# A change to a kernel

A Trainium2 kernel in Tile. Each change is traced through the code before it is run; then its result is given, and at the end why.

## The inputs

From the reference program:

~~~python
D_MODEL = 1024
BATCH = 1
SEQ = 1024
DEPTH = 2
CHUNK = 64
SB_HEADS = 8
SB_HEAD_DIM = D_MODEL // 16
SB_WIDTH = SB_HEADS * SB_HEAD_DIM
SB_BLOCK = 128
HG_HEAD_DIM = D_MODEL // 8
HG_HEADS = 4
HG_WIDTH = HG_HEADS * HG_HEAD_DIM
HG_CHUNK = CHUNK // 4
MIX_WIDTH = SB_WIDTH + HG_WIDTH
IN_WIDTH = 3 * SB_WIDTH + 4 * HG_WIDTH
SPLIT_POINTS = (SB_WIDTH, 2 * SB_WIDTH, 3 * SB_WIDTH,
                3 * SB_WIDTH + HG_WIDTH, 3 * SB_WIDTH + 2 * HG_WIDTH,
                3 * SB_WIDTH + 3 * HG_WIDTH)
CONV_WIDTH = 31
D_FF = 4 * D_MODEL
N_AB = (DEPTH + 1) // 2
N_CONV = DEPTH // 2
RMS_EPS = 1e-6
LN_EPS = 1e-5
kernel_name = "hybrid_stickbreak_hgrn2_conformer_trunk"
_first_inputs = setup_inputs
_narrow_inputs = setup_inputs
~~~

The reference program's inputs, by name, type and shape:

~~~text
x: float32 [1, 1024, 1024]
norm_mix_g: float32 [2, 1024]
norm_ffn_g: float32 [2, 1024]
w_in_ab: float32 [1, 1024, 3584]
w_out_ab: float32 [1, 1024, 1024]
hg_lb_logits: float32 [3, 512]
hg_norm_g: float32 [1, 4, 128]
conv_w_glu: float32 [1, 1024, 2048]
conv_b_glu: float32 [1, 2048]
conv_w_dw: float32 [1, 31, 1024]
conv_b_dw: float32 [1, 1024]
conv_ln_g: float32 [1, 1024]
conv_ln_b: float32 [1, 1024]
conv_w_pw: float32 [1, 1024, 1024]
conv_b_pw: float32 [1, 1024]
w_ff1: float32 [2, 1024, 4096]
w_ff2: float32 [2, 4096, 1024]
final_norm_g: float32 [1024]
~~~

## The kernel

This version passes the check below.

~~~python
from contextlib import ExitStack
import concourse.bass as bass
import concourse.tile as tile
from concourse import mybir
from concourse.masks import make_identity
from concourse._compat import with_exitstack
F32 = mybir.dt.float32
F32R = mybir.dt.float32r
BF16 = mybir.dt.bfloat16
AF = mybir.ActivationFunctionType
ALU = mybir.AluOpType
PSUM = bass.MemoryType.PSUM
P = 128
D = 1024
T = 1024
H = 512
KT = D // P
FT = 32
NTAP = 31
HALO = NTAP - 1
TOKENS = (
    "v0a B S qk1a qk0a f0a q0a g0a i0a i0b v0b qk0b q0b qk1b g0b f0b qk2a qk2b v1a v1b qk3a f1a q1b "
    "q1a qk3b i1b f1b i1a g1b g1a qk4a qk4b v2a v2b f2a q2a qk5a qk5b i2a f3a q3a g2a i3a g3a qk7a "
    "f2b qk6a v3a L4 q2b L0 i2b L5 g2b L1 qk6b L2 X qk7b L6 v3b L7 p5 p2 p0 p3 p4 p1 p6 p7 L3 "
    "o5 o2 o0 o3 o4 o1 o6 o7 q3b N i3b "
    "f3b g3b m m m m m m m m m m m m m m m m ")
A_SPANS = [
    (4, 7, 9.5, 12.5), (3, 8, 13, 13.2), (17, 18, 18, 20), (18.5, 21, 24, 29.5), (31, 33, 33.5, 37),
    (35.5, 37.5, 37.5, 41.9), (46.5, 49, 55, 63), (48.5, 52, 67, 76)
]
G_SPANS = [
    (4.5, 8), (14, 19), (22, 28), (26, 32), (34.5, 40), (54, 60), (39, 43), (69, 79)
]
GF = 8
XW = 2
Z_PANELS = (2, 3)
PRIO, SPRIO = 400, 800
V_MIX, V_FFN, V_LB, V_HGN = 0, 16, 32, 44
V_BGLU, V_DW, V_BDW, V_LNG, V_LNB, V_BPW, V_FIN = 48, 64, 312, 320, 328, 336, 344
NV = 352
@with_exitstack
def kernel_body(
    ctx: ExitStack,
    tc: tile.TileContext,
    xT: bass.AP,
    vecs: bass.AP,
    w_in: bass.AP,
    w_out: bass.AP,
    w_glu: bass.AP,
    w_pw: bass.AP,
    w_ff1: bass.AP,
    w_ff2: bass.AP,
    out: bass.AP,
):
    nc = tc.nc
    PE, ACT, DVE, POOL = nc.tensor, nc.scalar, nc.vector, nc.gpsimd
    const = ctx.enter_context(tc.tile_pool(name="const", bufs=1))
    wp = ctx.enter_context(tc.tile_pool(name="wp", bufs=3))
    up = ctx.enter_context(tc.tile_pool(name="up", bufs=16))
    hx = ctx.enter_context(tc.tile_pool(name="hx", bufs=2 * KT))
    tp = ctx.enter_context(tc.tile_pool(name="tp", bufs=2))
    pm = ctx.enter_context(tc.tile_pool(name="pm", bufs=2, space=PSUM))
    vec = const.tile([P, NV], F32, name="vec")
    nc.scalar.dma_start(vec[:, :V_BGLU], vecs[:, :V_BGLU])
    ones = const.tile([P, 2], F32, name="ones")
    DVE.memset(ones, 1.0)
    nhalf = const.tile([P, 4], F32, name="nhalf")
    POOL.memset(nhalf, -0.5)
    one = tp.tile([P, H], F32, tag="sq", name="one")[:, :P]
    make_identity(nc, one)
    identr = const.tile([P, P], F32R, name="identr")
    ACT.activation(identr, one, AF.Copy)
    ident = identr.bitcast(F32)
    onesr = const.tile([P, P], F32R, name="onesr")
    DVE.memset(onesr.bitcast(F32), 1.0)
    const.tile([P, 96], F32, name="align")
    o_dram = [tc.dram_tile([P, T], F32, name=f"o_dram{i}") for i in range(KT)]
    def panel(src, n, hl=None):
        raw = wp.tile([P, KT * P], F32, tag="wraw", name="wraw", bufs=2)
        to = raw[:, :n]
        nc.sync.dma_start(to if len(src.shape) == 2 else to.rearrange("p (g c) -> p g c", g=src.shape[1]), src)
        if hl is None:
            t = wp.tile([P, 2, KT * P], F32R, tag="whl", name="whl")
            hl = t[:, 0], t[:, 1]
        hi, lo = hl
        with tc.high_priority(offset=PRIO):
            ACT.activation(hi[:, :n], raw[:, :n], AF.Copy)
            DVE.tensor_tensor(lo[:, :n], raw[:, :n], hi[:, :n].bitcast(F32), ALU.subtract)
        return hi, lo
    def gemm(ps, hl, mov, koff=0, start=True, stop=True):
        n = len(mov)
        whi, wlo = hl
        for k in range(n):
            c = slice((k + koff) * P, (k + koff + 1) * P)
            hi, lo = mov[k]
            PE.matmul(ps, whi[:, c], hi, start=start and k == 0, stop=False)
            PE.matmul(ps, whi[:, c], lo, start=False, stop=False)
            PE.matmul(ps, wlo[:, c], hi, start=False, stop=stop and k == n - 1)
    def stats(pool, tag, src, count, eps, dst, wide=False):
        keep = isinstance(dst, int)
        n = (dst if keep else dst.shape[-1]) // P
        with tc.high_priority(offset=SPRIO):
            ps = pool.tile([P, H], F32, tag=tag, name="st")
            if wide:
                src = [y for x in src for y in split2(x)]
            by = onesr if wide else ones
            for c, i in [(c, i) for i in range(len(src)) for c in range(n)] if keep else \
                    [(c, i) for c in range(n) for i in range(len(src))]:
                PE.matmul(ps[:, 2 * c:2 * c + 2], src[i][:, c * P:(c + 1) * P], by[:, 0:2],
                          start=i == 0 and (c == 0 or not keep), stop=i == len(src) - 1, skip_group_check=True)
            m = tp.tile([P, 4], F32, tag="st_m", name="st_m")[:, :n]
            DVE.tensor_scalar(m, ps[:, 0:2 * n:2], 1.0 / count, eps, ALU.mult, ALU.add)
            r = tp.tile([P, 4], F32, tag="st_r", name="st_r")[:, :n]
            POOL.tensor_tensor(r, m, nhalf[:, :n], ALU.pow)
            t = tp.tile([P, 4], F32, tag="st_t", name="st_t")[:, :n]
            DVE.tensor_tensor(t, r, r, ALU.mult)
            DVE.scalar_tensor_tensor(t, t, -0.5, m, ALU.mult, ALU.mult)
            DVE.scalar_tensor_tensor(r, t, 1.5, r, ALU.add, ALU.mult)
            if keep:
                pb = pool.tile([P, H], F32, tag=tag, name="stb")
                for c in range(n):
                    PE.matmul(pb[:, c * P:(c + 1) * P], r[:, c:c + 1].broadcast_to([P, P]), ident,
                              start=True, stop=True, skip_group_check=True)
                return pb[:, :n * P]
            rr = tp.tile([P, 2, 4], F32R, tag="st_rr", name="st_rr")[:, :, :n]
            DVE.tensor_copy(rr[:, 0], r)
            DVE.tensor_tensor(rr[:, 1], r, rr[:, 0].bitcast(F32), ALU.subtract)
            pb = pool.tile([P, H], F32, tag=tag, name="stb")
            if wide:
                for i in range(2):
                    d = tp.tile([P, H], F32R, tag="sq", name="diag").rearrange("p (c q) -> p c q", c=4)[:, :n]
                    if i:
                        for c in range(n):
                            ACT.activation(d[:, c], ident, AF.Copy, scale=rr[:, i, c:c + 1].bitcast(F32))
                    else:
                        DVE.tensor_tensor(d, ident.unsqueeze(1).broadcast_to([P, n, P]),
                                          rr[:, i].bitcast(F32).unsqueeze(2).broadcast_to([P, n, P]), ALU.mult)
                    PE.matmul(pb[:, :n * P], onesr, d.rearrange("p c q -> p (c q)"), start=i == 0, stop=i == 1)
            else:
                for c in range(n):
                    for i in range(2):
                        PE.matmul(pb[:, c * P:(c + 1) * P], rr[:, i, c:c + 1].broadcast_to([P, P]), identr,
                                  start=i == 0, stop=i == 1, skip_group_check=True)
            ACT.activation(dst, pb[:, :n * P], AF.Copy)
    def split2(x):
        hi, lo = [tp.tile([P, H], F32R, tag="sq", name=f"s{i}")[:, :x.shape[-1]] for i in range(2)]
        ACT.activation(hi, x, AF.Copy)
        DVE.tensor_tensor(lo, x, hi.bitcast(F32), ALU.subtract)
        return [hi, lo]
    def colsum_sq(src, w=H, order=range(KT), two=False):
        acc = tp.tile([P, H], F32, tag="acc", name="acc", bufs=1)[:, :w]
        for i, k in enumerate(order):
            x = src(k)
            if i == 0:
                ACT.activation(acc, x, AF.Square)
            else:
                sq = tp.tile([P, H], F32, tag="sq", name="sq")[:, :w]
                ACT.activation(sq, x, AF.Square)
                if not two or i < KT - 1:
                    DVE.tensor_tensor(acc, acc, sq, ALU.add)
        return [acc, sq] if two else [acc]
    def split(t, x):
        ACT.activation(t[:, 0], x, AF.Copy)
        DVE.tensor_tensor(t[:, 1], x, t[:, 0].bitcast(F32), ALU.subtract)
    def utile(name):
        return up.tile([P, 2, H], F32R, tag="u", name=name)
    def parts(ts):
        return [(t[:, 0], t[:, 1]) for t in ts]
    def htile(name):
        return hx.tile([P, H], F32, tag="hx", name=name)
    def scaled(src, gcol, r):
        us = []
        for k in range(KT):
            t = tp.tile([P, H], F32, tag="sq", name="un")
            DVE.scalar_tensor_tensor(t, src(k), vec[:, gcol + k:gcol + k + 1], r, ALU.mult, ALU.mult)
            us.append(utile("u"))
            split(us[k], t)
        return parts(us)
    s1 = ctx.enter_context(ExitStack())
    tp.tile([P, 64], F32, tag="align", name="align", bufs=1)
    wk = s1.enter_context(tc.tile_pool(name="wk", bufs=1))
    for tag, n, bufs, dt in (("rm0", H, 1, F32), ("raw", H, 2, F32), ("ot", H, 2, F32), ("vn", T, 1, F32),
                             ("kd", T, 3, F32R), ("qs", H, 3, F32R), ("vh0", H, 2, F32R), ("vh1", H, 1, F32R),
                             ("ke", T, 3, F32), ("wt", T, 2, F32R), ("kn", H, 1, F32)):
        wk.tile([P, n], dt, tag=tag, name=tag, bufs=bufs)
    kl = [wk.tile([P, T], F32R, name=f"kl{h}") for h in range(2)]
    pz = s1.enter_context(tc.tile_pool(name="pz", bufs=2, space=PSUM))
    N_QK, N_V, N_F, N_Q, N_I, N_G = 0, 8, 12, 16, 20, 24
    wl = []
    def w_panel(n):
        for m, hl in wl:
            if m == n:
                return hl
        hl = panel(w_in[n], D)
        wl.append((n, hl))
        if len(wl) > 2:
            wl.pop(0)
        return hl
    xs = [[htile("xk") for _ in range(KT)] for _ in range(2)]
    def x_in(hf, k0=0):
        for k in range(k0, KT):
            nc.sync.dma_start(xs[hf][k], xT[:, k, hf * H:(hf + 1) * H])
            if hf == 0 and k == XW:
                w_panel(N_QK)
    raw = wp.tile([P, KT * P], F32, tag="wraw", name="wraw", bufs=2)
    t = wp.tile([P, 2, KT * P], F32R, tag="whl", name="whl")
    for i in range(2):
        c = slice(i * D // 2, (i + 1) * D // 2)
        nc.sync.dma_start(raw[:, c], w_in[N_V][:, c])
        with tc.high_priority(offset=PRIO):
            ACT.activation(t[:, 0, c], raw[:, c], AF.Copy)
            DVE.tensor_tensor(t[:, 1, c], raw[:, c], t[:, 0, c].bitcast(F32), ALU.subtract)
        if i == 0:
            nc.sync.dma_start(xs[0][0], xT[:, 0, 0:H])
    wl.append((N_V, (t[:, 0], t[:, 1])))
    x_in(0, 1)
    nc.sync.dma_start(vec[:, V_BGLU:], vecs[:, V_BGLU:])
    us = []
    for k in range(KT):
        us.append(utile("u"))
        g = vec[:, V_MIX + k:V_MIX + k + 1]
        with tc.high_priority(offset=PRIO):
            ACT.activation(us[k][:, 0], xs[0][k], AF.Copy, scale=g)
            DVE.scalar_tensor_tensor(us[k][:, 1], xs[0][k], g, us[k][:, 0].bitcast(F32), ALU.mult, ALU.subtract)
    u0 = [parts(us), None]
    rm0 = wk.tile([P, H], F32, tag="rm0", name="rm0")
    with tc.high_priority(offset=PRIO):
        stats(pz, "tr", colsum_sq(lambda k: xs[0][k], order=(7, 0, 1, 2, 3, 4, 5, 6), two=True), D, 1e-6, rm0)
    def norm1():
        rm1 = wk.tile([P, H], F32, tag="ot", name="rm1", bufs=2)
        stats(pz, "tr", colsum_sq(lambda k: xs[1][k], two=True), D, 1e-6, rm1)
        u0[1] = scaled(lambda k: xs[1][k], V_MIX, rm1)
    lg = vec[:, V_LB:V_LB + 12].rearrange("p (r h) -> p r h", r=3)
    lb = const.tile([P, 4], F32, name="lb")
    lbc = const.tile([P, 4], F32, name="lbc")
    mx = wk.tile([P, 4], F32, tag="tot", name="lbmx")
    ex = wk.tile([P, 3, 4], F32, tag="rtot", name="lbex")
    DVE.tensor_tensor(mx, lg[:, 0], lg[:, 1], ALU.max)
    DVE.tensor_tensor(mx, mx, lg[:, 2], ALU.max)
    for r in range(3):
        DVE.tensor_tensor(ex[:, r], lg[:, r], mx, ALU.subtract)
    ACT.activation(ex, ex, AF.Exp)
    DVE.tensor_tensor(mx, ex[:, 0], ex[:, 1], ALU.add)
    DVE.tensor_tensor(mx, mx, ex[:, 2], ALU.add)
    DVE.reciprocal(mx, mx)
    DVE.tensor_tensor(lb, ex[:, 0], mx, ALU.mult)
    DVE.tensor_scalar(lbc, lb, -1.0, 1.0, ALU.mult, ALU.add)
    cmask = wk.tile([P, P], BF16, name="cmask")
    POOL.memset(cmask, 1.0)
    POOL.affine_select(cmask, cmask, pattern=[[1, P]], compare_op=ALU.is_ge, fill=0.0,
                       base=0, channel_multiplier=-1)
    cm = cmask.rearrange("p (b s) -> p b s", s=32)
    POOL.affine_select(cm, cm, pattern=[[-32, 4], [0, 32]], compare_op=ALU.is_ge,
                       fill=0.0, base=0, channel_multiplier=1)
    done, begun = set(), []
    def proj(n, hf, turn=False):
        if len(begun) in Z_PANELS:
            ps = pz.tile([P, H], F32, tag="z", name="mmz")
        else:
            ps = pm.tile([P, H], F32, tag="mm", name="mm")
        begun.append(n)
        gemm(ps, w_panel(n), u0[hf])
        if hf and not turn:
            return ps
        raw = wk.tile([P, H], F32, tag="raw", name="raw", bufs=2)
        with tc.high_priority(offset=PRIO):
            if hf:
                ACT.activation(raw, ps, AF.Copy)
            else:
                DVE.tensor_tensor(raw, ps, rm0, ALU.mult)
            if turn:
                if turn is not True:
                    raw = turn(raw)
                for c in range(4):
                    PE.transpose(ps[:, c * P:(c + 1) * P], raw[:, c * P:(c + 1) * P], ident)
                return ps.rearrange("p (c f) -> p c f", c=4)
        return raw
    POOL.memset(kl[0][64:128].bitcast(F32), 0.0)
    POOL.memset(kl[1][0:64].bitcast(F32), 0.0)
    qs, kd, vn, vh, vl, vx = {}, {}, {}, {}, {}, {}
    def v_proj(pr, hf):
        if hf == 0:
            vn[pr] = wk.tile([P, KT, P], F32, tag="vn", name="vn")
            vl[pr] = wk.tile([P, KT], F32, tag="vl", name="vl", bufs=2)
            vx[pr] = wk.tile([P, KT], F32, tag="vx", name="vx", bufs=2)
        def differ(v):
            dv = wk.tile([P, H], F32, tag="raw", name="dv", bufs=2)
            DVE.tensor_tensor(dv[:, 1:], v[:, :-1], v[:, 1:], ALU.subtract)
            if hf == 0:
                DVE.tensor_scalar(dv[:, 0:1], v[:, 0:1], -1.0, None, ALU.mult)
            else:
                DVE.tensor_tensor(dv[:, 0:1], vl[pr][:, 3:4], v[:, 0:1], ALU.subtract)
            DVE.tensor_copy(vl[pr][:, 4 * hf:4 * hf + 4], v[:, P - 1::P])
            for a, b in ((slice(0, 64), slice(64, 128)), (slice(64, 128), slice(0, 64))):
                DVE.tensor_copy(vx[pr][a, 4 * hf:4 * hf + 4], v[b, P - 1::P])
            return dv
        pt = proj(N_V + pr, hf, turn=differ)
        with tc.high_priority(offset=PRIO):
            ACT.activation(vn[pr][:, 4 * hf:4 * hf + 4], pt, AF.Copy)
    def qk_proj(hd, hf):
        assert hd < 2 or (hd // 2 - 1, 1, hd % 2) in done
        if hf == 0:
            kd[hd] = wk.tile([P, T], F32R, tag="kd", name="kd", bufs=3)
        qs[hd, hf] = wk.tile([P, H], F32R, tag="qs", name="qs", bufs=3)
        a, b = (slice(0, 64), slice(64, 128)) if hd % 2 == 0 else (slice(64, 128), slice(0, 64))
        tk = slice(hf * H, (hf + 1) * H)
        ps = proj(N_QK + hd, hf)
        with tc.high_priority(offset=PRIO):
            ACT.activation(kd[hd][b, tk], ps[b], AF.Copy)
            ACT.activation(qs[hd, hf][a], ps[a], AF.Copy)
            DVE.tensor_tensor(kl[hd % 2][a, tk], ps[b], kd[hd][b, tk].bitcast(F32), ALU.subtract)
            DVE.tensor_tensor(qs[hd, hf][b], ps[a], qs[hd, hf][a].bitcast(F32), ALU.subtract)
        nc.gpsimd.dma_start(kd[hd][a, tk], kd[hd][b, tk])
    def v_split(hd, hf):
        h = hd % 2
        t = wk.tile([P, 4, P], F32R, tag=f"vh{hf}", name="vh", bufs=2 - hf)
        hi, lo = t[:, :, 64 * h:64 * h + 64], t[:, :, 64 - 64 * h:128 - 64 * h]
        src = vn[hd // 2][:, 4 * hf:4 * hf + 4, 64 * h:64 * h + 64]
        ACT.activation(hi, src, AF.Copy)
        DVE.tensor_tensor(lo, src, hi.bitcast(F32), ALU.subtract)
        vh[hd, hf] = t
    def attn(hd, hf):
        rows = slice(0, 64) if hd % 2 == 0 else slice(64, 128)
        other = slice(64, 128) if hd % 2 == 0 else slice(0, 64)
        live = {}
        def weights(i):
            nk = (i + 1) * P
            ke = wk.tile([P, T], F32, tag="ke", name="ke", bufs=3)
            q = slice((i % 4) * P, (i % 4 + 1) * P)
            for c0 in range(0, nk, H):
                w = min(H, nk - c0)
                z = pz.tile([P, H], F32, tag="z", name="z")
                PE.matmul(z[:, :w], qs[hd, hf][:, q], kd[hd][:, c0:c0 + w], start=True, stop=False)
                PE.matmul(z[:, :w], qs[hd, hf][:, q], kl[hd % 2][:, c0:c0 + w], start=False, stop=True)
                ACT.activation(ke[:, c0:c0 + w], z[:, :w], AF.Sigmoid, scale=-0.125)
            POOL.affine_select(ke[:, nk - P:nk], ke[:, nk - P:nk], pattern=[[-1, P]], compare_op=ALU.is_gt,
                               fill=1.0, base=0, channel_multiplier=1)
            kr = ke[:, 0:nk][:, ::-1]
            DVE.tensor_tensor_scan(kr, kr, kr, 1.0, ALU.mult, ALU.min)
            live[i] = ke
        def apply(g, nb, b0):
            qo = g * 256
            i0 = 4 * hf + 2 * g
            pt = pz.tile([P, H], F32, tag="tr", name="wtr")
            pairs = [(0, 0), (0, 1), (1, 0), (1, 1)]
            last = b0 == nb - 2
            if last:
                pairs.remove((1, 0))
            for x, (b, i) in enumerate(pairs):
                PE.transpose(pt[:, x * P:(x + 1) * P],
                             live[i0 + i][:, (b0 + b) * P:(b0 + b + 1) * P], ident)
            n = len(pairs) * P
            wt = wk.tile([P, 2, H], F32R, tag="wt", name="wt", bufs=2)
            ACT.activation(wt[:, 0, :n], pt[:, :n], AF.Copy)
            DVE.tensor_tensor(wt[:, 1, :n], pt[:, :n], wt[:, 0, :n].bitcast(F32), ALU.subtract)
            def mul(b, part, start, stop):
                o = P if last and b == 1 else 0
                PE.matmul(live["av"][:, qo + o:qo + 256], vh[hd, (b0 + b) // 4][:, (b0 + b) % 4, :],
                          wt[:, part, b * 256:b * 256 + 256 - o],
                          start=start, stop=stop, skip_group_check=not (start or stop))
            mul(0, 0, last, False)
            mul(1, 0, False, False)
            mul(1, 1, False, False)
            mul(0, 1, False, b0 == 0)
        def begin():
            v_split(hd, hf)
            live["av"] = pz.tile([P, H], F32, tag="av", name="av")
        def end():
            ot = wk.tile([P, H], F32, tag="ot", name="ot", bufs=2)
            for c in range(4):
                cc = slice(c * P, (c + 1) * P)
                ACT.activation(ot[rows, cc], live["av"][other, cc], AF.Identity,
                               bias=vx[hd // 2][other, 4 * hf + c:4 * hf + c + 1])
            DVE.tensor_tensor(ot[rows], live["av"][rows], ot[rows], ALU.add)
            done.add((hd // 2, hf, hd % 2))
            nc.scalar.dma_start(o_dram[hd // 2][rows, hf * H:(hf + 1) * H], ot[rows])
        steps = [begin]
        for g in range(2):
            i0 = 4 * hf + 2 * g
            steps += [lambda i=i0: weights(i), lambda i=i0 + 1: weights(i)]
            steps += [lambda g=g, nb=i0 + 2, b0=b0: apply(g, nb, b0) for b0 in range(i0, -1, -2)]
        return steps + [end]
    two = lambda t: t.rearrange("p (b two) -> p b two", two=2)
    bc = lambda t, n, s: t.unsqueeze(2).broadcast_to([P, n, s])
    hin, carry = {}, {}
    def hg_proj(hd, what, hf):
        n = {"f": N_F, "q": N_Q, "i": N_I, "g": N_G}[what] + hd
        src = proj(n, hf, turn=what == "i")
        t = htile("h" + what)
        with tc.high_priority(offset=PRIO):
            if what == "f":
                ACT.activation(t, src, AF.Sigmoid)
                ACT.activation(t, t, AF.Identity, scale=lbc[:, hd:hd + 1], bias=lb[:, hd:hd + 1])
            elif what == "q":
                ACT.activation(t, src, AF.Copy)
            elif what == "i":
                t = t.rearrange("p (c v) -> p c v", c=4)
                ACT.activation(t, src, AF.Copy)
            elif what == "g":
                ACT.activation(t, src, AF.Sigmoid)
                DVE.tensor_tensor(t, t, src, ALU.mult)
        hin[hd, what, hf] = t
    def hg(hd, hf, dst):
        L = {}
        def gates():
            ff, qd = hin[hd, "f", hf], hin[hd, "q", hf]
            pp = L["pp"] = htile("hp")
            b16 = lambda t: t.rearrange("p (b s) -> p b s", s=16)
            POOL.memset(pp, 0.0)
            DVE.tensor_copy(b16(pp)[:, :, 0], b16(ff)[:, :, 0])
            DVE.memset(b16(ff)[:, :, 0], 0.0)
            DVE.tensor_tensor_scan(pp, ff, pp, 1.0, ALU.mult, ALU.add)
            tot = wk.tile([P, 32], F32, tag="tot", name="tot")
            DVE.tensor_copy(tot, b16(pp)[:, :, 15])
            rr = wk.tile([P, H], F32, tag="kn", name="rest")
            POOL.memset(rr, 0.0)
            POOL.memset(b16(rr)[:, :, 15], 1.0)
            back = rr[:, 0:H - 1][:, ::-1]
            DVE.tensor_tensor_scan(back, ff[:, 1:H][:, ::-1], back, 1.0, ALU.mult, ALU.add)
            DVE.tensor_tensor(qd, qd, pp, ALU.mult)
            DVE.tensor_copy(b16(ff)[:, :, 0], b16(pp)[:, :, 0])
            ACT.activation(ff, ff, AF.Copy, scale=-1.0, bias=1.0)
            L["rtot"] = wk.tile([P, 32], F32, tag="rtot", name="rtot")
            DVE.reciprocal(L["rtot"], tot)
            DVE.tensor_tensor(ff, ff, rr, ALU.mult)
            L["tots"] = [tot]
            for lv in range(3):
                n = 16 >> lv
                x = wk.tile([P, n], F32, tag=f"tot{n}", name="tots")
                DVE.tensor_tensor(x, two(L["tots"][-1])[:, :, 0], two(L["tots"][-1])[:, :, 1], ALU.mult)
                L["tots"].append(x)
        def scores(s=None):
            ff, qd = hin[hd, "f", hf], hin[hd, "q", hf]
            z = pz.tile([P, 4, P], F32, tag="z", name="zs")
            for c in range(4):
                cc = slice(c * P, (c + 1) * P)
                to, q = z[:, c], qd[:, cc]
                if s is not None:
                    to = to[:, :P // 2]
                    q = q.rearrange("p (b two s) -> p b two s", two=2, s=s)[:, :, 1]
                PE.matmul(to, ff[:, cc], q, start=True, stop=True, skip_group_check=True)
            return z
        def level0():
            ff, qd, tot = hin[hd, "f", hf], hin[hd, "q", hf], L["tots"][0]
            b32 = lambda t: t.rearrange("p (b two s) -> p b two s", two=2, s=16)
            rtot = two(L["rtot"])
            DVE.tensor_tensor(b32(qd)[:, :, 0], b32(qd)[:, :, 0], bc(rtot[:, :, 0], 16, 16), ALU.mult)
            DVE.tensor_tensor(b32(ff)[:, :, 1], b32(ff)[:, :, 1], bc(rtot[:, :, 1], 16, 16), ALU.mult)
            L["sT"] = L["pp"].rearrange("p (c q) -> p c q", c=4)
            z = scores()
            DVE.tensor_tensor(L["sT"], z, cmask.unsqueeze(1).broadcast_to([P, 4, P]), ALU.mult)
            w32 = lambda t: t.rearrange("p (b s) -> p b s", s=32)
            DVE.tensor_tensor(w32(qd), w32(qd), bc(two(tot)[:, :, 0], 16, 32), ALU.mult)
            DVE.tensor_tensor(w32(ff), w32(ff), bc(two(tot)[:, :, 1], 16, 32), ALU.mult)
        def level(lv):
            ff, qd, sT = hin[hd, "f", hf], hin[hd, "q", hf], L["sT"]
            s = 16 << lv
            z = scores(s)
            for b in range(0, P, 2 * s):
                ACT.activation(sT[b:b + s, :, b + s:b + 2 * s], z[b:b + s, :, b // 2:b // 2 + s], AF.Copy)
            nb = H // (2 * s)
            qv = qd.rearrange("p (b two s) -> p b two s", two=2, s=s)
            kv = ff.rearrange("p (b two s) -> p b two s", two=2, s=s)
            tv = two(L["tots"][lv])
            DVE.tensor_tensor(qv[:, :, 1], qv[:, :, 1], bc(tv[:, :, 0], nb, s), ALU.mult)
            DVE.tensor_tensor(kv[:, :, 0], kv[:, :, 0], bc(tv[:, :, 1], nb, s), ALU.mult)
        def state():
            ff, iv = hin[hd, "f", hf], hin[hd, "i", hf]
            pt = pz.tile([P, 4, P], F32, tag="tr", name="ktr")
            for c in range(4):
                PE.transpose(pt[:, c], ff[:, c * P:(c + 1) * P], ident)
            kn = wk.tile([P, H], F32, tag="kn", name="kn").rearrange("p (c d) -> p c d", c=4)
            ACT.activation(kn, pt, AF.Copy)
            n = 4 if hf == 0 else 3
            kv = pz.tile([P, 4, P], F32, tag="tr", name="kv")
            for c in range(n):
                PE.matmul(kv[:, c], kn[:, c], iv[:, c], start=True, stop=True, skip_group_check=True)
            before = [carry[hd] if hf else None]
            st = tp.tile([P, H], F32, tag="sq", name="state").rearrange("p (c v) -> p c v", c=4)
            for c in range(n):
                if c == 3:
                    carry[hd] = new = wk.tile([P, P], F32, tag=f"carry{hd % 2}", name="carry")
                else:
                    new = st[:, c]
                if before[-1] is None:
                    DVE.tensor_copy(new, kv[:, c])
                else:
                    DVE.scalar_tensor_tensor(new, before[-1], L["tots"][3][:, c:c + 1], kv[:, c],
                                             ALU.mult, ALU.add)
                before.append(new)
            L["before"] = before
        def output():
            qd, iv, before = hin[hd, "q", hf], hin[hd, "i", hf], L["before"]
            av = pz.tile([P, 4, P], F32, tag="av", name="ho")
            for c in range(4):
                PE.matmul(av[:, c], iv[:, c], L["sT"][:, c], start=True, stop=before[c] is None)
                if before[c] is not None:
                    PE.matmul(av[:, c], before[c], qd[:, c * P:(c + 1) * P], start=False, stop=True)
            L["av"] = av.rearrange("p c q -> p (c q)")
            sq = tp.tile([P, H], F32, tag="sq", name="hsq")
            ACT.activation(sq, L["av"], AF.Square)
            L["rh"] = wk.tile([P, H], F32, tag="ot", name="hrh", bufs=2)
            stats(pz, "tr", [sq], P, 1e-6, L["rh"])
        def finish():
            rh = L["rh"]
            DVE.scalar_tensor_tensor(rh, L["av"], vec[:, V_HGN + hd:V_HGN + hd + 1], rh, ALU.mult, ALU.mult)
            DVE.tensor_tensor(rh, rh, hin[hd, "g", hf], ALU.mult)
            dst(rh)
        return [gates, level0, lambda: level(1), lambda: level(2), state, output, finish]
    def spread(*spans):
        todo = [(a + (b - a) * (i + 0.5) / len(x), j, i) for j, (x, a, b) in enumerate(spans)
                for i in range(len(x))]
        for _, j, i in sorted(todo):
            spans[j][0][i]()
    ht = [[None] * KT, [None] * KT]
    def hs(hf):
        return lambda k: ht[hf][k]
    def o_out(k, hf):
        def put(t):
            done.add((k, hf))
            nc.scalar.dma_start(o_dram[k][:, hf * H:(hf + 1) * H], t)
        return put
    def load_o(hf, k):
        assert all(d in done for d in ([(k, hf)] if k > 3 else [(k, hf, 0), (k, hf, 1)])), (hf, k)
        raw = tp.tile([P, H], F32, tag="acc", name="oraw", bufs=1)
        nc.scalar.dma_start(raw, o_dram[k][:, hf * H:(hf + 1) * H])
        ou[hf, k] = utile("ou")
        split(ou[hf, k], raw)
    def project(w, u, hf, bias=None, ns=range(KT), part=None):
        for n in ns:
            if part is None:
                hl = panel(w[n], D)
            else:
                c = slice(part.start * P, part.stop * P)
                hl = panel(w[n].rearrange("p (g c) -> p g c", g=2)[:, :, c], 2 * (c.stop - c.start))
            ps = pm.tile([P, H], F32, tag="mm", name="mm")
            gemm(ps, hl, u)
            d = hs(hf)(n)
            done.add(("o", n))
            with tc.high_priority(offset=PRIO):
                if bias is None:
                    DVE.tensor_tensor(d, d, ps, ALU.add)
                else:
                    DVE.scalar_tensor_tensor(d, ps, vec[:, bias + n:bias + n + 1], d, ALU.add, ALU.add)
    ou = {}
    def load_x(hf):
        for n in range(KT):
            ht[hf][n] = htile("ht")
            nc.scalar.dma_start(ht[hf][n], xT[:, n, hf * H:(hf + 1) * H])
    late = []
    def mm():
        return late[3].tile([P, H], F32, tag="mm2", name="mm2", bufs=4) if late else \
            pm.tile([P, H], F32, tag="mm", name="mm")
    def norm(hf, gcol):
        acc = colsum_sq(hs(hf))
        if late:
            r = rt()
            stats(late[3], "st", acc, D, 1e-6, r, wide=True)
        else:
            r = wk.tile([P, H], F32, tag="rm0", name="rbc0")
            stats(pz, "tr", acc, D, 1e-6, r)
        return scaled(hs(hf), gcol, r)
    def rt():
        return late[0].tile([P, H], F32, tag="rbc", name="rbc", bufs=2)
    def mlp_norm(layer, hf):
        return norm(hf, V_FFN + 8 * layer)
    def mlp(layer, hf, u, last=None):
        held = {}
        w2 = lambda n, hl=None: panel(w_ff2[layer, n, :, f0 * P:(f0 + GF) * P], GF * P, hl)
        for f0 in range(0, FT, GF):
            hid = []
            for f in range(f0, f0 + GF):
                hl = panel(w_ff1[layer, f], D)
                ps = mm()
                gemm(ps, hl, u)
                with tc.high_priority(offset=PRIO):
                    if late:
                        t = late[0].tile([P, H], F32, tag="relu", name="relu")
                        hh = late[1].tile([P, 2, H], F32R, tag="hid", name="hid")
                        s = late[0].tile([P, H], F32, tag="sqr", name="sqr")
                    else:
                        t = wk.tile([P, H], F32, tag="raw", name="relu", bufs=2)
                        hh = utile("hid")
                        s = wk.tile([P, H], F32, tag="raw", name="sqr", bufs=2)
                    ACT.activation(t, ps, AF.Relu)
                    ACT.activation(hh[:, 0], t, AF.Square)
                    ACT.activation(s, t, AF.Square)
                    DVE.tensor_tensor(hh[:, 1], s, hh[:, 0].bitcast(F32), ALU.subtract)
                hid.append(hh)
                if last is not None and f >= FT - 4:
                    n = f - FT + 4
                    held[n] = [utile("w2").rearrange("p a b -> p (a b)") for _ in range(2)]
                    w2(n, held[n])
                yield
            if last is not None and f0 == FT - GF:
                break
            for n in range(KT):
                hl = w2(n)
                ps = mm()
                gemm(ps, hl, parts(hid))
                d = hs(hf)(n)
                with tc.high_priority(offset=PRIO):
                    DVE.tensor_tensor(d, d, ps, ALU.add)
                yield
        if last is None:
            return
        for q in range(2):
            tk = slice(q * H // 2, (q + 1) * H // 2)
            order = (7, 6, 5, 0, 1, 2, 3, 4) if q else range(KT)
            for n in order:
                if n > 3 and (q == 0 or n == 4):
                    held[n] = w2(n)
                ps = mm()[:, :H // 2]
                gemm(ps, held[n], [(hi[:, tk], lo[:, tk]) for hi, lo in parts(hid)])
                d = hs(hf)(n)[:, tk]
                with tc.high_priority(offset=PRIO):
                    DVE.tensor_tensor(d, d, ps, ALU.add)
                yield
            last(tk, order)
    ms = []
    def ou_parts(hf, ks=range(KT)):
        return parts([ou[hf, k] for k in ks])
    O_PARTS = {"p": ((0, 1, 2, 4, 5, 6), slice(0, 3)), "o": ((3, 7), slice(3, 4))}
    def first_norm():
        assert all(("o", n) in done for n in range(KT))
        ms.append(mlp(0, 0, mlp_norm(0, 0)))
    gemms = []
    place = 0
    for name in TOKENS.split():
        f, n = name[0], name[1:]
        if f == "L":
            step = lambda k=int(n): load_o(0, k)
        elif f == "X":
            step = lambda: load_x(0)
        elif f == "B":
            step = lambda: x_in(1)
        elif f == "S":
            step = norm1
        elif f == "N":
            step = first_norm
        elif f == "m":
            step = lambda: next(ms[0])
        elif f in O_PARTS:
            step = lambda n=int(n), ks=O_PARTS[f][0], p=O_PARTS[f][1]: \
                project(w_out, ou_parts(0, ks), 0, ns=[n], part=p)
        else:
            f, n, hf = name[:-2], int(name[-2]), "ab".index(name[-1])
            if f == "v":
                step = lambda n=n, hf=hf: v_proj(n, hf)
            elif f == "qk":
                step = lambda n=n, hf=hf: qk_proj(n, hf)
            else:
                step = lambda f=f, n=n, hf=hf: hg_proj(n, f, hf)
        gemms.append(([step], place, place + 1))
        place += 0 if f in "LXNBS" else len(O_PARTS[f][0]) / KT if f in O_PARTS else 1
    spans = gemms
    for hd, (a, b, c, d) in enumerate(A_SPANS):
        spans += [(attn(hd, 0), a, b), (attn(hd, 1), c, d)]
    for n, (a, b) in enumerate(G_SPANS):
        spans.append((hg(n // 2, n % 2, o_out(4 + n // 2, n % 2)), a, b))
    spread(*spans)
    s1.close()
    tq = ctx.enter_context(tc.tile_pool(name="tq", bufs=2))
    hid_p = ctx.enter_context(tc.tile_pool(name="hid", bufs=9))
    cv = ctx.enter_context(tc.tile_pool(name="cv", bufs=1))
    pm2 = ctx.enter_context(tc.tile_pool(name="pm2", bufs=1, space=PSUM))
    late += [tq, hid_p, cv, pm2]
    halo = cv.tile([P, KT, HALO], F32, name="halo")
    def glu(hf, u, c):
        hl = panel(w_glu[KT + c], D)
        pg = pm.tile([P, H], F32, tag="mm", name="pg")
        gemm(pg, hl, u)
        hl = panel(w_glu[c], D)
        pa = pm.tile([P, H], F32, tag="mm", name="pa")
        gemm(pa, hl, u)
        a = cv.tile([P, HALO + H], F32, tag="ay", name="a", bufs=9)
        tg = tq.tile([P, H], F32, tag="tg", name="tg", bufs=1)
        with tc.high_priority(offset=PRIO):
            ACT.activation(tg, pg, AF.Sigmoid, bias=vec[:, V_BGLU + KT + c:V_BGLU + KT + c + 1])
            DVE.scalar_tensor_tensor(a[:, HALO:], pa, vec[:, V_BGLU + c:V_BGLU + c + 1], tg, ALU.add, ALU.mult)
            if hf == 0:
                POOL.memset(a[:, :HALO], 0.0)
                POOL.tensor_copy(halo[:, c], a[:, H:H + HALO])
            else:
                POOL.tensor_copy(a[:, :HALO], halo[:, c])
        return a
    def conv(a, c):
        y = cv.tile([P, HALO + H], F32, tag="ay", name="y", bufs=9)
        y = y[:, :H]
        w = lambda j: vec[:, V_DW + c * NTAP + j:V_DW + c * NTAP + j + 1]
        DVE.tensor_scalar(y, a[:, 0:H], w(0), vec[:, V_BDW + c:V_BDW + c + 1], ALU.mult, ALU.add)
        for j in range(1, NTAP):
            DVE.scalar_tensor_tensor(y, a[:, j:j + H], w(j), y, ALU.mult, ALU.add)
        return y
    def ln_silu(ys):
        acc = tp.tile([P, H], F32, tag="acc", name="lacc", bufs=1)
        DVE.tensor_tensor(acc, ys[0], ys[1], ALU.add)
        for c in range(2, KT):
            DVE.tensor_tensor(acc, acc, ys[c], ALU.add)
        ps = pm2.tile([P, H], F32, tag="st", name="mean")
        for i, x in enumerate(split2(acc)):
            PE.matmul(ps, onesr, x, start=i == 0, stop=i == 1)
        mu = tp.tile([P, H], F32, tag="sq", name="mu")
        ACT.activation(mu, ps, AF.Copy, scale=1.0 / D)
        for c in range(KT):
            DVE.tensor_tensor(ys[c], ys[c], mu, ALU.subtract)
        r = rt()
        stats(pm2, "st", colsum_sq(lambda c: ys[c]), D, 1e-5, r, wide=True)
        res = []
        for c in range(KT):
            DVE.tensor_tensor(ys[c], ys[c], r, ALU.mult)
            DVE.tensor_scalar(ys[c], ys[c], vec[:, V_LNG + c:V_LNG + c + 1],
                              vec[:, V_LNB + c:V_LNB + c + 1], ALU.mult, ALU.add)
            sg = tp.tile([P, H], F32, tag="sq", name="sg")
            ACT.activation(sg, ys[c], AF.Sigmoid)
            DVE.tensor_tensor(sg, ys[c], sg, ALU.mult)
            res.append(utile("cu"))
            split(res[c], sg)
        return parts(res)
    def pw(cu, hf):
        project(w_pw, cu, hf, V_BPW)
    def final(hf, tk=slice(0, H), order=range(KT)):
        w = tk.stop - tk.start
        src = lambda k: ht[hf][k][:, tk]
        side = ()
        if w < H:
            acc = colsum_sq(src, w, order, two=True)
            if tk.stop == H:
                side = order[1:6:2]
                for k in side:
                    g = vec[:, V_FIN + k:V_FIN + k + 1]
                    POOL.tensor_scalar(src(k), src(k), g, 1.0, ALU.mult, ALU.mult)
            r = stats(pm2, "st", acc, D, 1e-6, w)
            if side:
                rs = rt()[:, :w]
                ACT.activation(rs, r, AF.Copy)
        else:
            r = rt()
            stats(pm2, "st", colsum_sq(src, w, order), D, 1e-6, r, wide=True)
        for k in order:
            o = src(k)
            if k in side:
                POOL.tensor_tensor(o, o, rs, ALU.mult)
                nc.sync.dma_start(out[:, k, hf * H + tk.start:hf * H + tk.stop], o)
                continue
            DVE.scalar_tensor_tensor(o, o, vec[:, V_FIN + k:V_FIN + k + 1], r, ALU.mult, ALU.mult)
            nc.scalar.dma_start(out[:, k, hf * H + tk.start:hf * H + tk.stop], o)
    def steps(gen, n=None):
        for _ in range(n if n is not None else 1000):
            if next(gen, gen) is gen:
                break
    def glu_conv(hf, u, gen, skip):
        ys = []
        for c in range(KT):
            a = glu(hf, u, c)
            ys.append(conv(a, c))
            if c >= skip:
                steps(gen, 4)
        steps(gen, 4 * skip)
        return ys
    m = ms[0]
    load_x(1)
    for k in (4, 5, 6, 0, 1, 2, 7, 3):
        steps(m, 1)
        load_o(1, k)
    steps(m, 8)
    project(w_out, ou_parts(1), 1)
    steps(m, 16)
    ub = mlp_norm(0, 1)
    steps(m)
    ug = norm(0, V_MIX + 8)
    m = mlp(0, 1, ub)
    steps(m, 8)
    ys = glu_conv(0, ug, m, 0)
    cu = ln_silu(ys)
    steps(m)
    ug = norm(1, V_MIX + 8)
    pw(cu, 0)
    ua = mlp_norm(1, 0)
    m = mlp(1, 0, ua)
    ys = glu_conv(1, ug, m, 3)
    cu = ln_silu(ys)
    steps(m, 24)
    pw(cu, 1)
    ub = mlp_norm(1, 1)
    steps(m)
    final(0)
    steps(mlp(1, 1, ub, lambda tk, order: final(1, tk, order)))
def _panels(w):
    import numpy as np
    k, n = w.shape
    return np.ascontiguousarray(w.reshape(k // P, P, n // P, P).transpose(2, 1, 0, 3).reshape(n // P, P, k))
def _cols(v):
    import numpy as np
    return np.ascontiguousarray(v.reshape(-1, P).T)
def layout(inputs):
    import numpy as np
    a = {k: np.asarray(v) for k, v in inputs.items()}
    cols = []
    for hd in range(8):
        qk = [np.arange(64) + 64 * hd, np.arange(64) + 512 + 64 * hd]
        cols += qk if hd % 2 == 0 else qk[::-1]
    cols = np.concatenate(cols + [np.arange(512) + c for c in (1024, 2048, 1536, 2560, 3072)])
    dw = a["conv_w_dw"][0].T.reshape(KT, P, NTAP).transpose(1, 0, 2).reshape(P, KT * NTAP)
    vecs = np.concatenate([
        _cols(a["norm_mix_g"]), _cols(a["norm_ffn_g"]), _cols(a["hg_lb_logits"]), _cols(a["hg_norm_g"]),
        _cols(a["conv_b_glu"]), dw, _cols(a["conv_b_dw"]), _cols(a["conv_ln_g"]), _cols(a["conv_ln_b"]),
        _cols(a["conv_b_pw"]), _cols(a["final_norm_g"])], axis=1)
    return {
        "xT": np.ascontiguousarray(a["x"][0].T.reshape(KT, P, T).transpose(1, 0, 2)),
        "vecs": np.ascontiguousarray(vecs),
        "w_in": _panels(a["w_in_ab"][0][:, cols]),
        "w_out": _panels(a["w_out_ab"][0]),
        "w_glu": _panels(a["conv_w_glu"][0]),
        "w_pw": _panels(a["conv_w_pw"][0]),
        "w_ff1": np.stack([_panels(w) for w in a["w_ff1"]]),
        "w_ff2": np.stack([_panels(w) for w in a["w_ff2"]]),
    }
def kernel(**inputs):
    import numpy as np
    import concourse.bacc as _bacc
    import concourse.tile as _tile
    from concourse import mybir as _mybir
    from concourse.bass_utils import run_bass_kernel_spmd as _run
    nc = _bacc.Bacc("TRN2", target_bir_lowering=False, num_devices=1)
    arrays = layout(inputs)
    args = [nc.dram_tensor(k, v.shape, _mybir.dt.from_np(v.dtype), kind="ExternalInput").ap()
            for k, v in arrays.items()]
    args.append(nc.dram_tensor("outT", (P, KT, T), F32, kind="ExternalOutput").ap())
    with _tile.TileContext(nc, schedule_with_timeline_sim=True) as tc:
        kernel_body(tc, *args)
    r = _run(nc, [arrays], core_ids=[0])
    got = r.results[0]["outT"]
    return np.ascontiguousarray(got.transpose(2, 1, 0).reshape(1, T, D))
~~~

## The check

Each version is built for the chip and then run in the instruction-level simulator with its race detector on. The run must end, and the outputs must be finite and agree with the reference within bounds. A version can fail by a data race, a semaphore race, a deadlock, NaN or inf, wrong values, a read of memory that it has not written, or a refusal by the build. The simulator fills memory that was never written with NaN and refuses most reads of bytes that still belong to an earlier tile. Tile gives a tile its slot at its first write; tiles of one tag take their slots in the order in which the code first writes them, while other ready work may be reordered; a deadlock over slots is found when the kernel is built.

## Change 1, to the kernel above

~~~diff
--- before.py
+++ after.py
@@ -21,15 +21,14 @@
 TOKENS = (
     "v0a B S qk1a qk0a f0a q0a g0a i0a i0b v0b qk0b q0b qk1b g0b f0b qk2a qk2b v1a v1b qk3a f1a q1b "
     "q1a qk3b i1b f1b i1a g1b g1a qk4a qk4b v2a v2b f2a q2a qk5a qk5b i2a f3a q3a g2a i3a g3a qk7a "
-    "f2b qk6a v3a L4 q2b L0 i2b L5 g2b L1 qk6b L2 X qk7b L6 v3b L7 p5 p2 p0 p3 p4 p1 p6 p7 L3 "
-    "o5 o2 o0 o3 o4 o1 o6 o7 q3b N i3b "
-    "f3b g3b m m m m m m m m m m m m m m m m ")
+    "f2b qk6a v3a L4 q2b L0 i2b L5 g2b L1 "
+    "L2 X L6 L7 p5 p2 p0 p3 p4 p1 p6 p7 q3b L3 o5 o2 o0 o3 o4 o1 o6 o7 i3b N f3b g3b qk6b v3b qk7b m m m m m m m m m m m m m m m m ")
 A_SPANS = [
     (4, 7, 9.5, 12.5), (3, 8, 13, 13.2), (17, 18, 18, 20), (18.5, 21, 24, 29.5), (31, 33, 33.5, 37),
-    (35.5, 37.5, 37.5, 41.9), (46.5, 49, 55, 63), (48.5, 52, 67, 76)
+    (35.5, 37.5, 37.5, 41.9), (45.5,49,62.5,73),(47,53,65,79)
 ]
 G_SPANS = [
-    (4.5, 8), (14, 19), (22, 28), (26, 32), (34.5, 40), (54, 60), (39, 43), (69, 79)
+    (4.5, 8), (14, 19), (22, 28), (26, 32), (34.5, 40), (53,60),(39,43),(66,79)
 ]
 GF = 8
 XW = 2
~~~

### Trace

1. Hunks.
 - `TOKENS`: `qk6b`, `v3b`, `qk7b` move behind `g3b`; `L2 X L6 L7` and the p group close up; `q3b` goes before `L3`, `i3b` before `N`. Touched: pools `up`, `hx`, `wp`, tags `kd`, `qs`, `vn`.
 - `A_SPANS`: head 6 becomes (45.5,49,62.5,73), head 7 (47,53,65,79). Touched: tags `vh0`, `vh1`, `ke`, `wt`, PSUM tags `z`, `tr`, `av`.
 - `G_SPANS`: entry 5 becomes (53,60), entry 7 (66,79). Touched: `hx`, `tr`, `av`.

2. Places from the loop `place += ...`: v3a 45, q2b 46, i2b 47, g2b 48, p5 49 to p7 54.25, q3b 55, o5 56 to o7 57.75, i3b 58, f3b 59, g3b 60, qk6b 61, v3b 62, qk7b 63, first m 64. A token runs at place + 0.5; ties go in list order.

3. Do the asserts hold? `load_o` for L3 at 56.5 needs (3,0,0) and (3,0,1): attention 6 half 0 ends at 48.81, attention 7 half 0 at 52.67. `first_norm` at 59.5 follows o7 at 58.25. `qk_proj` for heads 6 and 7 needs (2,1,0) and (2,1,1), finished by 36.9 and 41.73. All hold.

4. Does pool `up` (16) overflow? u0[0] is last read by v3a at 45.5, before L4 at 46.5, so the eight `ou` tiles take its slots. At `N` the `ou` tiles have been read by the p and o groups, so the new `u` tiles fit. `hid` starts at 64.5, after u0[1] ends with qk7b at 63.5. 8 + 8 = 16 throughout.

5. Does `hx` (16) overflow? At f3b the live set is eight `ht`, g2b, q3b, i3b and f3b, since `state` (57.5) and `output` (58.5) have finished with f2b, q2b, i2b and hp. That is 12.

6. Is data present before attention 6 half 1? `begin` is at 62.90, after v3b at 62.5, and `weights(4)` is at 63.71, after qk6b at 61.5. For head 7, qk7b at 63.5 precedes 65.54. Sources are in place.

7. Now the overlap of the two second halves. Each has 13 steps: begin, w4, w5, apply b0=4,2,0, w6, w7, apply b0=6,4,2,0, end. Head 6 is at 62.5 + 10.5(i+0.5)/13, head 7 at 65 + 14(i+0.5)/13. Merged: 6w4 63.71, 6w5 64.52, 6a4 65.33, 7begin 65.54, 6a2 66.13, 7w4 66.62, 6a0 66.94, 7w5 67.69, 6w6 67.75, 6w7 68.56, 7a4 68.77, 6a6 69.37, 7a2 69.85, 6a4' 70.17, 7a0 70.92. The old spans (55,63) and (67,76) never met.

8. Does `ke` with `bufs=3` suffice? First writes go 6k4, 6k5, 7k4, 7k5, 6k6, 6k7. The first three fill the slots. 6a0 frees 6k4 and 6k5, which 7k5 and 6k6 take. 6k7 then finds 7k4, 7k5 and 6k6. 6k6 is read until head 6's last apply, whose group also needs 6k7. So 6k7 must wait for 7k4 or 7k5, last read by the transposes of 7a0.

9. Can 7a0's transposes run ahead, since other ready work may be reordered? They write a `tr` tile, two slots, first written in the order 7a4, 6a6, 7a2, 6a4', 7a0. 7a4's tile drains into its `wt` tile. 6a6's tile gets its first transpose from 6k6, then waits for `live[7]`, which is 6k7. `wt` order is 7a4, 6a6, 7a2, so 6a6's `wt` cannot be written, and 7a2's must stay behind it; 7a2's `tr` tile is not drained. Both `tr` slots are now held by 6a6 and 7a2. 6a4' and 7a0 get none. So 7k4 and 7k5 are never released and 6k7 never gets a slot: a cycle.

10. A second knot: `vh1` has `bufs=2 - hf`, one slot. `v_split(7,1)` at 65.54 needs the slot of vh[6,1], read until 6a4', which needs 6k7. 7a4's `mul` reads vh[7,1], so 7a4's `wt` is stuck also. The same cycle tightens.

11. Is the half-0 overlap also blocked? 7k1 at 48.67 comes after 6's last half-0 apply at 48.42, and `vh0` has two slots. It runs through. `av` (two slots) takes 6, 7, and `ho` at 76.21 after head 6 ends at 72.6; no extra fault.

12. The cycle over `ke`, `tr`, `wt` and `vh1` follows from code order alone and holds on any schedule; no race or wrong value is met earlier. The forecast is a slot deadlock, found when the kernel is built.

Verdict before the run: it deadlocks (chance of passing: 4 in 100).

### Result

The version deadlocked.

~~~text
DeadlockException: Deadlock detected!
Tile ht_6048 (needed by I-6049, InstDMACopy from kernel.py::548) is waiting for a slot of tag 'hx' of pool 'hx' (bufs=16); all of that tag's slots are held by hf_4933, hg_4969, hi_4773, hp_5268, hq_4594, ht_4257, ht_4259, ht_4261, ht_4263, ht_4265, ht_4267, ht_4269, ht_4271, ht_6042, ht_6044, ht_6046.
Tile vh_5202 (needed by I-5203, InstActivation from kernel.py::318) is waiting for a slot of tag 'vh1' of pool 'wk' (bufs=1); all of that tag's slots are held by vh_5051.
Tile zs_5429 (needed by I-5430, InstMatmult from kernel.py::440) is waiting for a slot of tag 'z' of pool 'pz' (bufs=2); all of that tag's slots are held by z_5404, z_5408.
Tile ke_5403 (needed by I-5407, InstActivation from kernel.py::334) is waiting for a slot of tag 'ke' (without tag= or offset=, a tile's tag is its name) of pool 'wk' (bufs=3); all of that tag's slots are held by ke_5255, ke_5340, ke_5353.
Tile wtr_5497 (needed by I-5498, InstMatmult from kernel.py::349) is waiting for a slot of tag 'tr' of pool 'pz' (bufs=2); all of that tag's slots are held by wtr_5437, wtr_5485.
Tile whl_6186 (needed by I-6187, InstActivation from kernel.py::86) is waiting for a slot of tag 'whl' (without tag= or offset=, a tile's tag is its name) of pool 'wp' (bufs=3); all of that tag's slots are held by whl_6060, whl_6102, whl_6144.
Tile wraw_6268 (needed by I-6269, InstDMACopy from kernel.py::80) is waiting for a slot of tag 'wraw' (without tag= or offset=, a tile's tag is its name) of pool 'wp' (bufs=2); all of that tag's slots are held by wraw_6184, wraw_6226.
If the tiles on a line above must be live at the same time, raise bufs= for their tag or give some of them another tag.
  line 829, in kernel: with _tile.TileContext(nc, schedule_with_timeline_sim=True) as tc:
~~~

## Trying a fix

Steps 8 to 10 found it: `ke_5403` is head 6's last `ke`, kept out by `ke_5255`, `ke_5340`, `ke_5353`; `vh_5202` is head 7's, behind `vh_5051`. The `tr` line closes it. Head 7's second half must begin after head 6's last `apply`.

~~~diff
--- before.py
+++ after.py
@@ -26,5 +26,5 @@
 A_SPANS = [
     (4, 7, 9.5, 12.5), (3, 8, 13, 13.2), (17, 18, 18, 20), (18.5, 21, 24, 29.5), (31, 33, 33.5, 37),
-    (35.5, 37.5, 37.5, 41.9), (45.5,49,62.5,73),(47,53,65,79)
+    (35.5, 37.5, 37.5, 41.9), (45.5,49,62.5,70),(47,53,70,79)
 ]
 G_SPANS = [
~~~

Head 6 runs from `begin` at 62.79 to `end` at 69.71, after v3b and qk6b; head 7 begins at 70.35. At most two `ke` tiles and one `vh1` tile are then live. The last `hg` overlaps both, but its `av` opens at 76.21, beside head 7's only: two slots. `hx` frees once `hg` finishes at 78.07. The remaining risk is a miscount hidden behind this deadlock in the moved tokens. Chance of passing: 90 in 100.

The patched version passed the check.

The pass confirms the spacing and that the check finds no further fault in the patched version; the patched version was not run on a chip. The patch cures the fault and keeps the `TOKENS` order, but gives up the overlap of the two second halves. "Must begin after head 6's last `apply`" is stricter than the fault: a slightly earlier `begin` could simply wait for `vh1`. No run tested that, nor any single hunk alone.

## Why change 1 failed

The deciding rule, stated with the check, is that same-tag tiles are first written in code order, and `spread` makes that order from the places. A step placed early can therefore hold a slot, or a turn in a tag, that a step of the other head needs before it can free its own. The old spans `(55, 63)` and `(67, 76)` kept the second halves of heads 6 and 7 apart.

On a chip. The build stops while the instructions are being ordered, so no program exists and nothing reaches a chip.

The trace in hindsight. The forecast was right. Steps 7 to 10 decided it: they merged the two spans, counted the `ke` slots, followed the wait through `tr` and `wt`, and found the `vh1` knot. Step 5's count of 12 in `hx` stands: the full `hx` list belongs to the later `load_x(1)`, which likely waits behind the jam. The patched version keeps the `TOKENS` order, the `G_SPANS` and all of `A_SPANS` but the second halves of heads 6 and 7, so the checks in steps 3 to 5 and the first-half count in step 11 hold there too. Step 6's conclusion also holds, though its times for the second halves change.

To carry over. When two pieces of work that share tags are moved to overlap, merge their steps in code order and count each shared tag (here `ke`, `vh1`, `tr`, `wt` among others) against its `bufs`. Check whether the next tile of one must wait for a slot that the other frees only after a step stuck behind the first.
